# A change to a kernel

A Trainium2 kernel in Tile. Each change is traced through the code before it is run; then its result is given, and at the end why.

## The inputs

From the reference program:

~~~python
D_MODEL = 1024
BATCH = 1
SEQ = 1024
DEPTH = 1
DEC_BATCH = 8
DEC_SEQ = 8
PAST_LEN = 8192
PAGE_SIZE = 128
MIX_WIDTH = D_MODEL // 2
HEAD_SIZE = 64
N_HEADS = MIX_WIDTH // HEAD_SIZE
D_DECAY_LORA = 64
D_AAA_LORA = 64
D_MV_LORA = 32
D_GATE_LORA = 128
POOL_WIDTH = D_MODEL // 2
POOL_WINDOWS = (2, 4, 8, 16)
N_POOL_GROUPS = len(POOL_WINDOWS)
POOL_GROUP = POOL_WIDTH // N_POOL_GROUPS
POOL_BUF = max(POOL_WINDOWS) - 1
D_FF = 4 * D_MODEL
N_BRANCHES = 2
RWKV_COLS = 3 * MIX_WIDTH + D_DECAY_LORA + D_AAA_LORA + D_GATE_LORA
IN_COLS = RWKV_COLS + POOL_WIDTH + N_BRANCHES * D_MODEL
RWKV_SPLITS = (MIX_WIDTH, 2 * MIX_WIDTH, 3 * MIX_WIDTH,
               3 * MIX_WIDTH + D_DECAY_LORA, 3 * MIX_WIDTH + D_DECAY_LORA + D_AAA_LORA)
NORM_EPS = 1e-6
GN_EPS = 64e-5
kernel_name = "rwkv7_pool_gated_hybrid_step"
V_NAMES = ("v0", "v1", "v2")
~~~

The reference program's inputs, by name, type and shape:

~~~text
x_prompt: float32 [1, 1024, 1024]
x_sample: float32 [8, 8, 1024]
state_shift: float32 [1, 8, 1792]
state_pool: float32 [1, 8, 15, 512]
state_wkv: float32 [1, 8, 8, 64, 64]
c_prompt: float32 [1, 1024]
c_sample: float32 [8, 1024]
w_ada_mix: float32 [1, 1024, 3072]
b_ada_mix: float32 [1, 3072]
norm_mix: float32 [1, 1024]
w_in: float32 [1, 1024, 4352]
mu_shift: float32 [1, 1792]
w0: float32 [1, 512]
w2: float32 [1, 64, 512]
a0: float32 [1, 512]
a2: float32 [1, 64, 512]
g2: float32 [1, 128, 512]
v0: float32 [0, 512]
v1: float32 [0, 512, 32]
v2: float32 [0, 32, 512]
k_k: float32 [1, 512]
k_a: float32 [1, 512]
r_k: float32 [1, 8, 64]
ln_w: float32 [1, 512]
ln_b: float32 [1, 512]
pool_w: float32 [1, 4, 128, 128]
pool_scale: float32 [1, 512]
w_br_rwkv: float32 [1, 512, 1024]
w_br_pool: float32 [1, 512, 1024]
w_out: float32 [1, 1024, 1024]
w_ada_mlp: float32 [1, 1024, 3072]
b_ada_mlp: float32 [1, 3072]
norm_mlp: float32 [1, 1024]
w_ff1: float32 [1, 1024, 4096]
w_ff2: float32 [1, 4096, 1024]
norm_final: float32 [1024]
~~~

## The kernel

This version passes the check below. Parts that the changes do not touch are left out, as marked.

~~~python
import heapq
import math
from contextlib import ExitStack
import numpy as np
import concourse.bass as bass
import concourse.tile as tile
from concourse import mybir
F32 = mybir.dt.float32
F32R = mybir.dt.float32r
BF16 = mybir.dt.bfloat16
AF = mybir.ActivationFunctionType
ALU = mybir.AluOpType
AX = mybir.AxisListType
PSUM = bass.MemoryType.PSUM
DRAM = bass.MemoryType.DRAM
P = 128
# ... lines 17 to 20 left out
NT = NPR + NSEQ * TS
CH = [(0, 364), (364, 362), (726, 362)]
WINS = (2, 4, 8, 16)
HC = 0.5 * math.exp(-0.5)
NORM_EPS = 1e-6
GN_EPS = 64e-5
KK_EPS = 1e-12
PC = {}
_n = 0
for _name, _w in (("mu", 14), ("w0", 4), ("a0", 4), ("k_k", 4), ("k_a", 4), ("r_k", 4), ("ln_w", 4), ("ln_b", 4),
                  ("pool_scale", 4), ("norm_mix", 8), ("norm_mlp", 8), ("norm_final", 8), ("b_mix", 24), ("b_mlp", 24)):
    PC[_name] = _n
    _n += _w
NPAR = _n
# ... lines 35 to 41 stand in the diff
def const_table():
    t = np.zeros((P, NKC), np.float32)
    def put(name, a):
        o, w = KC[name]
        t[:, o:o + w] = a
    r = np.arange(P)[:, None]
    put("ident", np.eye(P))
    put("bones", (r // 64) == (np.arange(P)[None] // 64))
    i = r % 64
    j = np.arange(64)[None]
    put("strict", i < j)
    put("incl", i <= j)
    put("strict8", (i < j) & (i // 8 == j // 8))
    put("incl8", (i <= j) & (i // 8 == j // 8))
    put("qm", (i // 8) == np.arange(8)[None])
    put("icnt", 1.0 / (np.arange(16)[None] + 1.0))
    t[:, KC["one0"][0]] = 1.0
    put("par", (r % 2) == np.arange(2)[None])
    j = np.arange(32)[None]
    put("m16", (r % 32 < 16) & (j >= 16))
# ... lines 62 to 67 stand in the diff
    OVER = {"vector": 80, "scalar": 95}
    def __init__(self, pace):
        self.pace, self.on = pace, False
        self.busy = {"vector": [], "scalar": [], "gpsimd": [], "sync": []}
        self.seen, self.slots, self.table = {}, {}, 0
        self.ledger = Ledger()
        self.line = None
    def row(self, tc):
        for line in self.line.values():
            for a, b in zip(line, line[1:]):
                tc.add_manual_dep(b, a.name, mybir.DependencyInfo(mybir.DependencyClass.NoSync, mybir.DependencyReason.DATA), reason="order")
        self.line = None
    def region(self, ap):
        w = ap.ap[0][0] or 1
        p0, lo = ap.offset // w, ap.offset % w
        return p0, p0 + ap.ap[0][1], lo, lo + sum(st * (n - 1) for st, n in ap.ap[1:]) + 1
    def touch(self, ap, reads):
        p0, p1, lo, hi = self.region(ap)
        t = self.slots.get(ap.tensor.name, (0.0,))[0]
        for (a, b, c, d), x in self.seen.get(ap.tensor.name, {}).items():
            if a < p1 and p0 < b and c < hi and lo < d:
# ... lines 89 to 118 left out
    def op(self, eng, name, a, kw):
        aps = [x for x in list(a) + list(kw.values()) if hasattr(x, "tensor")]
        out, ins = aps[0], aps[1:]
        n = math.prod(out.shape[1:])
        if "dma" in name:
            t = max([self.pace.t, self.touch(out, False)] + [self.touch(x, True) for x in ins])
            t += 2000 + out.shape[0] * n * 4 / 220 if out.shape[0] <= P else 4000
        else:
            m = max([n] + [math.prod(x.shape[1:]) for x in ins])
# ... lines 128 to 134 left out
            elif name == "reciprocal":
# ... lines 136 to 149 left out
class Ledger:
# ... lines 151 to 155 left out
    def begin(self):
        self.base = {k: len(names) for k, (_, names) in self.ring.items()}
    def tile(self, name, key, bufs):
        self.home[name] = key
        self.ring.setdefault(key, (bufs, []))[1].append(name)
    def cost(self, eng, op, out, ins, a):
        n = math.prod(out.shape[1:])
        m = max([n] + [math.prod(x.shape[1:]) for x in ins])
        full = [x for x in ins if math.prod(x.shape[1:]) > 1]
# ... lines 165 to 171 left out
        if op == "reciprocal":
            return 100 + 6.3 * n
        if op == "transpose":
            return 711 * n / 512 if out.shape[0] == 64 or bass.MemoryType.PSUM in str(ins[0].space) else 1080
# ... lines 176 to 181 left out
        if len(out.shape) == 2 and ins and len(ins[0].shape) == 4 and n < 460 and ins[0].shape[2] == ins[0].shape[3]:
# ... lines 183 to 186 left out
    def product(self, shape, n, dtype):
        if dtype == F32R:
            return n / 2.4 + 14
        if shape == (32, 32):
            return 22
        if max(shape) <= 64:
# ... lines 193 to 198 stand in the diff
    def region(self, ap):
        w = ap.ap[0][0] or 1
        p0, lo = ap.offset // w, ap.offset % w
        return w, p0, p0 + ap.ap[0][1], lo, lo + sum(st * (n - 1) for st, n in ap.ap[1:]) + 1
    def add(self, eng, ins, ns, out, reads, extra=0):
        i, before = len(self.ops), set()
# ... lines 205 to 217 left out
        self.ops.append((eng, ins, ns, before, [x for x in names if x in self.home], extra))
    def schedule(self):
# ... lines 220 to 222 left out
        left, after, follow = [0] * n, [[] for _ in range(n)], [[] for _ in range(n)]
        for i, (eng, _, _, before, _, _) in enumerate(ops):
# ... lines 225 to 229 left out
        for key, (bufs, names) in self.ring.items():
# ... lines 231 to 235 left out
            place.update((x, base + k - bufs) for k, x in enumerate(new))
            for x, y in zip(new, new[1:]):
# ... lines 238 to 268 left out
        for _ in range(n):
            while True:
                best = None
                if stands and left[stands[-1]] == -1:
                    i = stands[-1]
                    t, _ = clear(i)
# ... lines 275 to 287 left out
            _, _, ns, _, names, extra = ops[i]
# ... lines 289 to 357 left out
    def tile(self, *a, **kw):
        t = self.pool.tile(*a, **kw)
        if kw.get("tag"):
            self.c.ledger.tile(t.tensor.name, (id(self), kw["tag"]), kw["bufs"])
        if self.c.on and kw.get("tag") and kw["tag"] not in self.free:
            self.c.new(kw["tag"], kw["bufs"], t)
        return t
class Need:
    def __init__(self, k, aps, banks, wait, spare, slack):
        self.k, self.aps, self.banks, self.wait, self.spare, self.slack = k, aps, banks, wait, spare, slack
# ... lines 368 to 371 left out
class Room:
    wait = 0
# ... lines 374 to 379 left out
class Either:
# ... lines 381 to 389 left out
    def wait(self):
        return min([getattr(x[1], "wait", 0) for x in self.live if self.ok(x[1])] or [0])
    def __call__(self):
        return any(self.ok(x[1]) for x in self.live)
class Pace:
# ... lines 395 to 397 left out
    def run(self, back, fore=(), until=lambda: False):
# ... lines 399 to 401 left out
        while (live or busy) and not until():
            for i in sorted(live):
                r = live[i]
                if r() if callable(r) else r <= self.t:
                    since.setdefault(i, self.t)
                    if busy and not idle and not self.split() and self.t - since[i] < getattr(r, "wait", 0):
# ... lines 408 to 430 left out
class Job:
    def __init__(self, halves, begin=None, chunks=None, tags=("mm", "mm", "mm"), after=None, xs=None):
        self.halves, self.begin, self.chunks, self.tags, self.after, self.xs = halves, begin, chunks or CH, tags, after, xs
        self.hold, self.late = None, False
class Unit:
    def __init__(self, w, go, after=None):
        self.w, self.go, self.after = w, go, after
class K:
    def __init__(self, tc, io):
# ... lines 440 to 445 left out
        self.mode = None
# ... lines 447 to 450 left out
    def nm(self, s):
        self.n += 1
        return f"{s}_{self.n}"
    def par(self, name, b=0):
        c = PC[name] + b
        return self.part[:, c:c + 1]
    def kc(self, name):
        o, w = KC[name]
        return self.kct[:, o:o + w]
    def mm(self, out, lhsT, rhs, share=1.0, **kw):
        n, mode = math.prod(rhs.shape[1:]), tuple(32 if v <= 32 else 64 if v <= 64 else 128 for v in (lhsT.shape[0], math.prod(lhsT.shape[1:])))
        was = self.mode
        if mode != was:
            self.pace.t += 150 if self.clocks.on else 200
        self.mode = mode
        if self.clocks.on:
            self.pace.t = max(self.pace.t, self.clocks.ready(lhsT, rhs), self.clocks.touch(out, False) if kw.get("start") else 0.0)
        self.pace.t += n / 2.4 + 14 if rhs.dtype == F32R else self.took(n, mode) * share
        self.product(out, lhsT, rhs)
        r = self.nc.tensor.matmul(out, lhsT, rhs, **kw)
        if self.clocks.on:
            ledger = self.clocks.ledger
            ledger.add("tensor", r.ins, ledger.product(mode, n, rhs.dtype), out, [lhsT, rhs], 92 if mode != was else 0)
        return r
    def took(self, n, mode):
        if not self.clocks.on:
# ... lines 477 to 482 stand in the diff
    def product(self, out, *ins):
        if self.clocks.on:
            for x in ins:
                self.clocks.note(x, self.pace.t, True)
# ... lines 487 to 489 left out
    def need(self, *aps, banks=("w",), wait=1000, spare=300, slack=0):
        return Need(self, aps, banks, wait, spare, slack)
    def tr(self, out, in_, ident):
        if self.mode != (P, P):
            self.pace.t += 150 if self.clocks.on else 200
        self.mode = (P, P)
        if self.clocks.on:
            self.pace.t = max(self.pace.t, self.clocks.ready(in_), self.clocks.touch(out, False))
        ns = 2 * math.prod(ident.shape[1:]) / 2.4 + 3
# ... lines 499 to 510 left out
        hi = wp.tile([P, 512], F32R, tag="whi" + x, bufs=WB[1], name=self.nm("whi"))
        lo = wp.tile([P, 512], F32R, tag="wlo" + x, bufs=WB[1], name=self.nm("wlo"))
# ... lines 513 to 519 left out
        hi, lo = t[:, 0:512], t[:, 512:1024]
        nc.scalar.activation(hi, raw, AF.Copy)
        nc.vector.tensor_tensor(lo, raw, hi.bitcast(F32), op=ALU.subtract)
        return [(hi[:, q * 128:(q + 1) * 128], lo[:, q * 128:(q + 1) * 128]) for q in range(4)]
    def mm3(self, ps, w, xh, xl, first, last, **kw):
        self.mm(ps, w[0], xh, start=first, stop=False, **kw)
        self.mm(ps, w[0], xl, start=False, stop=False, **kw)
        self.mm(ps, w[1], xh, start=False, stop=last, **kw)
    def ps(self, tag):
        return self.pp.tile([P, 512], F32, tag=tag, bufs=self.pb[tag], name=self.nm(tag))
    def stream(self, jobs, order=None):
        flat = order or [(j, h) for j in jobs for h in range(len(j.halves) if isinstance(j, Job) else 1)]
        heavy = [k for k, (j, h, *qs) in enumerate(flat) if isinstance(j, Unit) or isinstance(j, Job) and (not qs or qs[0] == 0)]
        W = {}
        def load():
            if heavy:
                j, h = flat[heavy.pop(0)][:2]
                w = j.w if isinstance(j, Unit) else j.halves[h]
                W[id(j), h] = w() if callable(w) else self.weights(w)
        for _ in range(4 if self.deep else 2):
            load()
        return self.products(flat, W, load)
    def products(self, flat, W, load):
        for j, h, *qs in flat:
# ... lines 544 to 552 left out
            if h == 0 and (not qs or qs[0] == 0):
                if not j.hold:
                    j.consume = j.begin()
                j.pss = [self.ps(t) for _, t in zip(j.chunks, j.tags)]
# ... lines 557 to 591 left out
    def row(self, pool, tag, bufs, dt=F32, w=NT):
        return pool.tile([P, w], dt, tag=tag, bufs=bufs, name=self.nm(tag))
    def wt(self, over=None, dt=F32):
        t = self.row(self.p1, "wt", 5, dt)
        if over is not None and self.clocks.on:
            self.clocks.slots[t.tensor.name] = (self.clocks.last(over.tensor.name),)
        return t
# ... lines 599 to 605 left out
        nc.scalar.activation(th, c, AF.Tanh, scale=0.5)
        nc.vector.scalar_tensor_tensor(th, th, 1.0, c, op0=ALU.add, op1=ALU.mult)
        nc.vector.tensor_scalar(th, th, 0.5, None, op0=ALU.mult)
    def ada_part(self, name, g, tile_of, sb, dst, bias, blocks, gap, turn=2000, lead=0):
        nc = self.nc
        ps = self.ps("wc")
        for k2 in range(4):
# ... lines 613 to 618 left out
            for i in range(2):
                for h in range(2):
                    q = 64 * i + 32 * h
                    self.mm(ps[q:q + 32, :], self.sT[:, 2 * k2 + i, :], ws[i][:, h * 512:(h + 1) * 512], start=k2 == 0, stop=k2 == 3, tile_position=(0, q))
# ... lines 623 to 629 left out
        for i in range(4):
            self.mm(po[:, i * 18:(i + 1) * 18], sb[:, i * 128:(i + 1) * 128], self.kc("sel"), start=True, stop=True)
        b0, step = blocks[0], blocks[1] - blocks[0]
        pick = lambda t: t.rearrange("p (g h b) q -> p g h b q", h=2, b=4)[:, b0 // 8] if step == 4 else t.rearrange("p (h b) q -> p h b q", b=8)[:, 0:2, b0:b0 + 4]
        bb = pick(self.part[:, PC[bias]:PC[bias] + 24].unsqueeze(2))
# ... lines 635 to 641 left out
    def stats(self, po, t, blocks, first, last):
        for i, b in enumerate(blocks):
            m = len(blocks) if first and i == 0 else 1
            self.mm(po[:, i:i + m], t[:, b:b + 128], self.kc("one0")[:, :m], start=first and i == 0, stop=last and i == len(blocks) - 1)
    def rms(self, po, col, blocks, out, pool, gap=2000, tag="wc"):
        nc = self.nc
        k = len(blocks)
        r = self.cp.tile([P, 16], F32, tag="rt", bufs=2, name=self.nm("rt"))[:, :k]
        nc.scalar.activation(r, po[:, col:col + k], AF.Sqrt, bias=self.eps[:, 0:1], scale=1.0 / D)
        nc.vector.reciprocal(r, r)
        R = self.row(pool, "R", 1, w=(2 if pool is self.p2 else 9) * 128).rearrange("p (b j) -> p b j", j=128)
        nc.vector.tensor_copy(R[:, :k, :], r.unsqueeze(2).to_broadcast([P, k, 128]))
        yield gap
        for i in range(0, k, 4):
            m = min(4, k - i)
            ps = self.ps(tag)
            for j in range(m):
                self.tr(ps[:, j * 128:(j + 1) * 128], R[:, i + j, :], self.kc("ident"))
# ... lines 660 to 668 left out
    def spread(self, acc, tmp, out):
        nc, n = self.nc, acc.shape[1]
        hi, lo = (tmp[:, i * HALF:i * HALF + n] for i in range(2))
        self.halves(acc, hi, lo)
        yield 5000
        for c in range(0, n, HALF // 2):
            m = min(HALF // 2, n - c)
            ps = self.ps("wc")
            for i, x in enumerate((hi, lo)):
                self.mm(ps[:, :m], self.ones, x[:, c:c + m], start=i == 0, stop=i == 1)
            self.rinv(ps, m, out[:, c:c + m], 1.0 / D, 0)
    def rinv(self, ps, n, out, scale, eps):
        nc = self.nc
        nc.scalar.activation(out, ps[:, :n], AF.Sqrt, bias=self.eps[:, eps:eps + 1], scale=scale)
        for a in range(0, n, 182):
            nc.vector.reciprocal(out[:, a:min(a + 182, n)], out[:, a:min(a + 182, n)])
    def inv(self, ps, n, out, scale, eps):
        nc = self.nc
# ... lines 687 to 692 stand in the diff
    def sums(self, hi, lo):
        ps = self.ps("w")[:, :hi.shape[1]]
        for i, x in enumerate((hi, lo)):
            self.mm(ps, self.bones, x, start=i == 0, stop=i == 1)
        return ps
    def modulate(self, h, xn, g, am, kb, c0=0, n=NT, o=0):
        nc = self.nc
        m = min(n, NPR - c0)
        nc.scalar.activation(h[:, c0 - o:c0 - o + m], xn[:, c0 - o:c0 - o + m], AF.Identity, bias=am[:, kb, 0:1], scale=g[:, kb, 0:1])
# ... lines 702 to 706 left out
    def start(self, st, order):
        nc, io = self.nc, self.io
        self.am = self.cp.tile([P, 24, 9], F32, name="am")
        g = self.cp.tile([P, 8, 9], F32, name="g1")
# ... lines 711 to 715 left out
        pr, sa, N4 = slice(0, NPR), slice(NPR, NT), NT // 4
        warm = st.tile([P, 1], F32, name="warm")
        nc.scalar.activation(warm, self.eps[:, 0:1], AF.Sqrt)
        po = self.ps("w")
        xs = []
        for kb in range(8):
            x = self.row(st, "x", 8)
            nc.sync.dma_start(x, io["xT"][kb])
            xs.append(x)
            sq = self.row(st, "sq", 3)
            nc.scalar.activation(sq, x, AF.Square)
            nc.gpsimd.tensor_copy(smp[:, kb], x[:, sa])
            for i in range(4):
                self.mm(po[32 * i:32 * i + 32, :N4], even[:, :32], sq[:, i * N4:(i + 1) * N4], start=kb == 0, stop=kb == 7, tile_position=(0, 32 * i))
# ... lines 730 to 740 left out
        rb = self.row(st, "rb", 1)
        nc.scalar.activation(r, po[:, :N4], AF.Sqrt, bias=self.eps[:, 0:1], scale=32.0 / D)
        nc.vector.reciprocal(r, r)
        for i in range(4):
            ps = self.ps("mm")
            self.mm(ps[:, :N4], even[32 * i:32 * i + 32, :], r[32 * i:32 * i + 32, :], start=True, stop=True, tile_position=(32 * i, 0))
            c = slice(i * N4, (i + 1) * N4)
# ... lines 748 to 755 left out
        for i in range(2):
            ks = slice(4 * i, 4 * i + 4)
            nc.gpsimd.tensor_tensor(smp[:, ks], smp[:, ks], rb[:, sa].unsqueeze(1).to_broadcast([P, 4, 64]), op=ALU.mult)
        def scale(i):
            self.mod_scale(g, self.am, "norm_mix", 4 * i, 4 * i + 4)
        def sample(a, b):
            ks = slice(a, b)
# ... lines 763 to 766 left out
        def rows(kb):
            x, h, hi, lo = xs[kb], self.row(st, "h", 2)[:, pr], self.hh[kb], self.hl[kb]
# ... lines 769 to 779 left out
        for _ in go:
# ... lines 781 to 813 left out
        S = {}
# ... lines 815 to 847 left out
        S = {}
# ... lines 849 to 851 left out
        return Job(self.w_in(b), begin, after=lambda: nc.sync.dma_start(dst, S["th"][:, :NT]), xs=self.hx_rows)
    def pool_cols(self, g):
        nc = self.nc
        S = {}
# ... lines 856 to 868 left out
        def after():
# ... lines 870 to 876 left out
            A, B = self.row(self.pxp, "d", 1, w=PXW), S["B"]
# ... lines 878 to 888 left out
            nc.vector.tensor_tensor(zf[:, :f], s[:, 15:15 + f], self.kc("icnt")[:, :f], op=ALU.mult)
# ... lines 890 to 901 left out
    def pools(self):
        nc = self.nc
        self.pl = {}
        for g in range(4):
# ... lines 906 to 909 left out
            for c0, n in CH:
                m = min(n, NPR - c0)
                yield self.need(z[:, c0:c0 + m], plw, zs, wait=0, spare=6000)
# ... lines 913 to 916 left out
                sc = self.par("pool_scale", g)
                nc.scalar.activation(hi[:, c0:c0 + n], ps[:, :n], AF.Copy, scale=sc)
# ... lines 919 to 922 left out
    def front(self, f):
        nc, io = self.nc, self.io
        fs = slice(f * 128, (f + 1) * 128)
# ... lines 926 to 928 left out
        yield X(12)
        wa = self.wt()
        nc.sync.dma_start(wa, self.d_x[12])
        yield X(4 + f)
        k, kk = self.wt(), self.wt()
# ... lines 934 to 946 stand in the diff
            self.mm(ps[:, :n], w2a2[0:64, :], wa[0:64, c0:c0 + n], start=True, stop=True)
            nc.scalar.activation(t1[:, c0:c0 + n], ps[:, :n], AF.Tanh, bias=self.hp[:, f:f + 1], scale=0.5)
# ... lines 949 to 954 stand in the diff
        e = self.row(self.p1, "e", 1, w=1112)
        ev = e[:, :1040].rearrange("p (c j) -> p c j", j=65)
        es = e[:, 1040:1112].rearrange("p (c j) -> p c j", j=9)
        nc.gpsimd.memset(ev[:, :, 0], 1.0)
        nc.gpsimd.memset(es[:, :, 0], 1.0)
        end = self.sm.tile([P, 24], F32, tag="end", bufs=2, name=self.nm("end"))
        bk = self.p1.tile([P, NC, 2, 64], F32, tag="bk", bufs=1, name=self.nm("bk"))
        if f:
            yield lambda: ("c", f - 1, 0) in self.done
        for c0, n in FH:
            s, cs = slice(c0, c0 + n), slice(c0 // 64, (c0 + n) // 64)
            t, a, x = t1[:, s], tha[:, s], k[:, s]
            yield self.room()
            nc.vector.tensor_scalar(t, t, 1.0, None, op0=ALU.add)
            nc.vector.tensor_tensor_scan(t, self.kscan[:, :n], t, 0.0, ALU.mult, ALU.add)
            m = min(n, NPR - c0)
            nc.scalar.activation(ev[:, c0 // 64:(c0 + m) // 64, 1:65], cut(t1[:, c0:c0 + m]), AF.Exp, scale=-HC)
            if m < n:
# ... lines 973 to 979 stand in the diff
            nc.vector.tensor_tensor(cut(x), cut(x), g, op=ALU.mult)
            nc.vector.scalar_tensor_tensor(a, a, 1.0, kk[:, s], op0=ALU.add, op1=ALU.mult)
            for h, hs in enumerate(HB):
                yield self.room()
                nc.vector.tensor_tensor(bk[hs, cs, h, :], cut(x[hs]), cut(t[hs]), op=ALU.mult)
                nc.vector.scalar_tensor_tensor(bk[hs, cs, 1 - h, :], cut(a[hs]), 0.5, cut(t[hs]), op0=ALU.mult, op1=ALU.mult)
            if c0 == 0:
                yield self.room()
                self.cur = dict(bk=bk, end=end, kk=kk, r=r, ev=ev, es=es, z=self.z, qs={})
# ... lines 989 to 993 left out
        nc.vector.scalar_tensor_tensor(k, r, self.par("r_k", f), k, op0=ALU.mult, op1=ALU.mult)
        q = [self.wt(x, F32R) for x in (t1, tha)]
        self.halves(k, *q)
        v = self.wt(k)
        nc.sync.dma_start(v, self.d_x[8 + f])
        self.cur.update(q=q, v=v)
    def ra(self, d, u):
        nc, kk, r, ev, es = self.nc, d["kk"], d["r"], d["ev"], d["es"]
        C = 8 if u < 2 else 1
        cs = slice(8 * u, 8 * u + C)
        ra = self.p1.tile([P, C, 2, 64], F32, tag=f"ra{C}", bufs=2 if u < 2 else 1, name=self.nm("ra"))
        d["qs"][u] = dict(ra=ra)
        if u < 2:
            nc.vector.scalar_tensor_tensor(ra[:, :, 1, :], cut(kk[:, :NPR])[:, cs], -1.0, ev[:, cs, 0:64], op0=ALU.mult, op1=ALU.mult)
            nc.vector.tensor_tensor(ra[:, :, 0, :], cut(r[:, :NPR])[:, cs], ev[:, cs, 1:65], op=ALU.mult)
        else:
            nc.vector.scalar_tensor_tensor(cut8(ra[:, 0, 1, :]), cut8(kk[:, NPR:NT]), -1.0, es[:, :, 0:8], op0=ALU.mult, op1=ALU.mult)
# ... lines 1011 to 1017 left out
    def bonus(self, f, d):
        nc, (hi, lo), v, bv = self.nc, d["q"], d["v"], self.wt(d["kk"])
        for c0, n in CH:
            s = slice(c0, c0 + n)
            yield self.need(hi[:, s], lo[:, s], wait=0)
            nc.vector.tensor_tensor(bv[:, s], self.sums(hi[:, s], lo[:, s]), v[:, s], op=ALU.mult)
        nc.sync.dma_start(self.d_bv[f], bv)
    def unit(self, f, d, u):
        nc = self.nc
        bk, end, v, ad, ao = (d[k] for k in ("bk", "end", "v", "ad", "ao"))
        ident = self.kc("ident")
        prompt = u < 2
        c0, C = 8 * u, 8 if prompt else 1
        cs = slice(c0, c0 + C)
# ... lines 1032 to 1035 left out
        tl = lambda tag, shape, n=2: self.p1.tile([P, C] + shape, F32, tag=f"{tag}{C}", bufs=n if prompt else 1, name=self.nm(tag))
# ... lines 1037 to 1039 left out
        if prompt:
            at = Q["at"] = tl("at", [2, 64])
            ak = at[:, :, 1, :]
            rest = [uv[hs, :, 1 - h, :] for h, hs in enumerate(HB)]
            for h, hs in enumerate(HB):
                self.swap(rest[h], cut(self.d_x[8 + f][hs, c0 * 64:(c0 + C) * 64]))
            strict, incl = self.kc("strict"), self.kc("incl")
        else:
            strict, incl = self.kc("strict8"), self.kc("incl8")
            ak = Q["ak"] = tl("ak", [64])
        for a in range(0, C, 4):
            m = min(4, C - a)
            us = slice(a, a + m)
            cu = slice(c0 + a, c0 + a + m)
            yield self.need(bk[:, cu], ra[:, us], banks=("w", "w"))
            pss = [self.ps("w") for _ in HB]
# ... lines 1056 to 1083 left out
        ps = self.ps("w")
# ... lines 1085 to 1096 left out
        for a in range(0, C, 4):
            m = min(4, C - a)
            yield self.need(bh[:, a:a + m], wait=0, spare=900, slack=600)
# ... lines 1100 to 1122 left out
        nc.vector.tensor_tensor(cut32(n16), ad[:, :16, :], self.kc("m16").unsqueeze(1).to_broadcast([P, 16, 32]), op=ALU.mult)
# ... lines 1124 to 1126 left out
        at, prod, tt = layer(self.hv()), self.hv(), self.tt
# ... lines 1128 to 1149 left out
    def level(self, d):
# ... lines 1151 to 1153 left out
        at = lambda ps, g, c: ps[g, c * 32:(c + 1) * 32]
        tp = lambda g: dict(start=True, stop=True, tile_position=(g.start, g.start))
        yield self.need(n16, xd)
        ps = self.ps("w")
# ... lines 1158 to 1161 left out
        nc.vector.tensor_tensor(nd, cut32(ps), self.kc("i32").unsqueeze(1).to_broadcast([P, 16, 32]), op=ALU.add)
        yield self.need(nd, zd)
        ps = self.ps("w")
# ... lines 1165 to 1174 left out
        ps = self.ps("w")
        for c in range(16):
            for os in HB:
                lo = slice(os.start, os.start + 32)
                self.mm(ps[os.start + 32:os.start + 64, c * 32:(c + 1) * 32], ao[lo, c, :], x32[lo, c, :], start=True, stop=True,
                        tile_position=(os.start, os.start + 32))
# ... lines 1181 to 1185 left out
        ps = self.ps("w")
        for c in range(16):
            for os in HB:
                hi = slice(os.start + 32, os.start + 64)
                self.mm(ps[os.start:os.start + 32, c * 32:(c + 1) * 32], pt[hi, c, :], z[hi, c, 32:64], start=True, stop=True,
                        tile_position=(os.start + 32, os.start))
# ... lines 1192 to 1194 left out
    def affine(self, f, d):
        nc, z = self.nc, d["z"]
        def first(u, share=1.0):
            Q = d["qs"][u]
            uv, at = Q["uv"], Q["at"]
            pss = [self.ps("w") for _ in range(2)]
# ... lines 1201 to 1211 left out
        def second(u, tag="w", share=1.0):
            Q = d["qs"][u]
            ab, ra, w = Q["ab"], Q["ra"], Q["at"][:, :, 0, :]
            pss = [self.ps(tag) for _ in range(2)]
            for i in range(8):
                for h, hs in enumerate(HB):
                    os = HB[1 - h]
                    self.mm(pss[i // 4][hs, i % 4 * 128:(i % 4 + 1) * 128], w[os, i, :], ab[os, i, h, :], share=share, start=True, stop=True,
                            tile_position=(os.start, hs.start))
# ... lines 1221 to 1232 left out
        yield self.need(z, A[0], banks=("w", "w"))
# ... lines 1234 to 1244 left out
        yield self.need(A[1], B[1], banks=("w", "w"))
        beside(second(1))
        self.done.add(("s", f, 1))
    def chain(self, f, d):
        nc = self.nc
        end = d["end"]
        S = None
        for u in range(2):
# ... lines 1253 to 1261 left out
            for i in range(8):
                c = 8 * u + i
                at = slice(i * 64, (i + 1) * 64)
                S1 = self.sm.tile([P, 64], F32, tag="S", bufs=3, name=self.nm("S"))
                if S is None:
                    nc.vector.tensor_copy(S1, pn[:, at])
                else:
                    for hs in HB:
                        self.mm(pn[hs, at], ra[hs, i, 1, :], S[hs, :], start=False, stop=True, skip_group_check=True)
                    for hs, os in zip(HB, HB[::-1]):
                        self.mm(py[os, at], S[hs, :], ra[hs, i, 0, :], share=0.2, start=False, stop=True, skip_group_check=True,
                                tile_position=(hs.start, os.start))
                    nc.vector.scalar_tensor_tensor(S1, S, end[:, c:c + 1], pn[:, at], op0=ALU.mult, op1=ALU.add)
                S = S1
                if i < 7:
                    yield self.need(S, banks=(), wait=LS[f], spare=700)
# ... lines 1278 to 1289 left out
    def sample(self, f, d):
# ... lines 1291 to 1297 left out
        qm = self.kc("qm")
        um = iv()
        x, x2 = (sm.tile([P, 64], F32, tag="xs", bufs=2, name=self.nm("x")) for _ in range(2))
        yield self.need(ak, uv, s0, ra, banks=("w", "w"))
        px, ps = self.ps("w"), self.ps("w")
        for h, hs in enumerate(HB):
            os = HB[1 - h]
            self.mm(px[os, 0:64], ak[hs, 0, :], uv[hs, 0, h, :], start=True, stop=True, tile_position=(hs.start, os.start))
        for h, hs in enumerate(HB):
            os = HB[1 - h]
            self.mm(ps[os, :], ra[hs, 0, 1, :], s0[hs, :], start=True, stop=True, tile_position=(hs.start, os.start))
        nc.scalar.activation(x2, px[:, 0:64], AF.Copy)
        nc.vector.tensor_tensor(qv(um), qv(ps), qm.unsqueeze(2).to_broadcast([P, 8, 64]), op=ALU.mult)
        nc.vector.tensor_reduce(x, um.rearrange("p (q v) -> p v q", v=64), axis=AX.X, op=ALU.add)
        nc.gpsimd.tensor_tensor(x, x, x2, op=ALU.add)
        yield self.need(x, z)
# ... lines 1314 to 1316 left out
        for h, os in enumerate((HB[1], HB[0])):
            nc.scalar.activation(uv[os, 0, h, :], px[os, 0:64], AF.Copy)
        yield self.need(uv, ab, s0)
        py = self.ps("w")
        for h, hs in enumerate(HB):
# ... lines 1322 to 1332 left out
        for h in range(2):
            um = iv()
            nc.vector.tensor_tensor(qv(um), uv[:, 0, h, :].unsqueeze(1).to_broadcast([P, 8, 64]),
                                    qm.unsqueeze(2).to_broadcast([P, 8, 64]), op=ALU.mult)
            ums.append(um)
        yield self.need(*ums)
        pn = self.ps("w")
        for h, hs in enumerate(HB):
# ... lines 1341 to 1344 left out
    def post(self, f):
        nc = self.nc
        fs = slice(f * 128, (f + 1) * 128)
# ... lines 1348 to 1350 left out
        else:
            y = self.wt()
            nc.sync.dma_start(y, self.d_y[f])
        def gate(*over):
            g2 = self.sm.tile([P, P], F32, tag="sw", bufs=2, name=self.nm("sw"))
            nc.sync.dma_start(g2, self.io["g2"][:, fs])
            sg, bv = (self.wt(x) for x in over)
            nc.sync.dma_start(sg, self.d_x[13])
            nc.sync.dma_start(bv, self.d_bv[f])
            for c0, n in CH:
                yield self.need(g2, sg[:, c0:c0 + n], wait=0)
# ... lines 1362 to 1365 left out
        if last:
            bv, sg = yield from gate(*self.held[:2])
            sq = self.wt(self.held[2])
        else:
            sq = self.wt()
        def piece(c0, n):
            s = slice(c0, c0 + n)
            yield self.need(y[:, s], wait=0)
            ps = self.ps("w")
            self.mm(ps[:, :n], self.kc("bones"), y[:, s], start=True, stop=True)
# ... lines 1376 to 1390 stand in the diff
            for i in range(2):
                self.orr[i][3] = self.row(self.hx, "hx", 16, F32R)
            hi, lo = self.orr[0][3], self.orr[1][3]
            for c0, n in CH:
                s = slice(c0, c0 + n)
                nc.scalar.activation(hi[:, s], y[:, s], AF.Copy)
                nc.vector.tensor_tensor(lo[:, s], y[:, s], hi[:, s].bitcast(F32), op=ALU.subtract)
        else:
            hi, lo = (self.row(self.p1, "wt", 5, F32R) for _ in range(2))
            for c0, n in CH:
                self.halves(y[:, c0:c0 + n], hi[:, c0:c0 + n], lo[:, c0:c0 + n])
            for c0, n in CH:
                s = slice(c0, c0 + n)
# ... lines 1404 to 1419 stand in the diff
            nc.vector.tensor_tensor(y, y, bv, op=ALU.add)
            nc.vector.tensor_tensor(y, y, sg, op=ALU.mult)
            hi, lo = (self.row(self.p1, "wt", 5, F32R) for _ in range(2))
            self.halves(y, hi, lo)
            self.held = sg, y, hi
# ... lines 1425 to 1427 left out
    def heads(self):
        for f in range(4):
# ... lines 1430 to 1435 left out
            if f == 3:
                self.y3 = self.wt()
# ... lines 1438 to 1448 left out
    def ada_fill(self):
        wt = lambda: self.wt()[:, :1024]
        asb = self.wt()[:, :512]
        yield from self.ada_part("w_ada_mix", 2, wt, asb, self.am, "b_mix", (16, 20), 5000)
# ... lines 1453 to 1470 left out
    def run(self):
        tc, nc, io = self.tc, self.nc, self.io
        with ExitStack() as ctx:
            self.cp = ctx.enter_context(tc.tile_pool(name="cp", bufs=1))
# ... lines 1475 to 1481 left out
            self.d_t = [scratch(f"d_t{i}_", 8) for i in range(7)]
            self.pp, self.pb = Pool(self.clocks, ctx.enter_context(tc.tile_pool(name="pp", bufs=2, space=PSUM))), {"mm": 4, "w": 2, "wc": 2}
            self.part = self.cp.tile([P, NPAR], F32, name="part")
            nc.gpsimd.dma_start(self.part, io["par"])
# ... lines 1486 to 1493 stand in the diff
                nc.vector.tensor_scalar(self.hp[:, 4 * i:4 * i + 4], self.part[:, PC[nme]:PC[nme] + 4], 0.5, None, op0=ALU.mult)
            nc.vector.tensor_scalar(self.hp[:, 12:16], self.hp[:, 8:12], -1.0, 1.0, op0=ALU.mult, op1=ALU.add)
            self.mu1 = self.cp.tile([P, 14], F32, name="mu1")
            nc.vector.tensor_scalar(self.mu1, self.part[:, PC["mu"]:PC["mu"] + 14], -1.0, 1.0, op0=ALU.mult, op1=ALU.add)
            self.sst = self.cp.tile([P, 14, 8], F32, name="sst")
            nc.gpsimd.dma_start(self.sst, io["sst"])
            self.ns = self.cp.tile([P, 14, 9], F32, name="ns")
            self.aq = self.cp.tile([P, 24, 9], F32, name="aq")
            self.ada_load()
            self.hh, self.hl = [], []
            for _ in range(8):
                self.hh.append(self.row(self.hx, "hx", 16, F32R))
                self.hl.append(self.row(self.hx, "hx", 16, F32R))
# ... lines 1507 to 1512 left out
    def iv(self):
        return self.p1.tile([P, 32, 32], F32, tag="iv", bufs=2, name=self.nm("iv"))
    def hv(self):
        return self.p1.tile([P, 512], F32, tag="hv", bufs=3, name=self.nm("hv"))
    def phase1(self, ctx):
# ... lines 1518 to 1521 left out
        def sigm(t):
            nc.scalar.activation(t, t, AF.Tanh, scale=0.5)
# ... lines 1524 to 1536 left out
        with ExitStack() as cs:
            st = cs.enter_context(tc.tile_pool(name="st", bufs=1))
            back = self.start(st, order)
        self.sm = Pool(self.clocks, ctx.enter_context(tc.tile_pool(name="sm", bufs=1)))
        self.p1 = Pool(self.clocks, ctx.enter_context(tc.tile_pool(name="p1", bufs=1)))
# ... lines 1542 to 1546 left out
        self.bones = sm.tile([P, P], F32R, name="bones")
        nc.gpsimd.tensor_copy(self.bones, self.kc("bones"))
# ... lines 1549 to 1555 left out
        self.orr = [[None] * 4 for _ in range(2)]
        self.clocks.on = True
        self.clocks.ledger.begin()
        self.pace.split = lambda: self.mode != (P, P)
        self.pace.run(back, [self.chains(), self.heads(), self.pools(), self.or_rows()])
        self.clocks.on = False
# ... lines 1562 to 1585 left out
        S = {}
# ... lines 1587 to 1596 left out
    def pair(self, src, hi, lo, eng=None):
        self.nc.scalar.activation(hi, src, AF.Copy)
        (eng or self.nc.vector).tensor_tensor(lo, src, hi.bitcast(F32), op=ALU.subtract)
        return [(hi[:, q * 128:(q + 1) * 128], lo[:, q * 128:(q + 1) * 128]) for q in range(4)]
    def phase2(self):
# ... lines 1602 to 1739 left out
        def go(xs, banks, start, stop):
            def run(w):
                pss = banks()
# ... lines 1743 to 1749 left out
        def ff1_pair(j, early=False, rest=False):
            S, A, b11 = {}, {}, self.d_t[B11][j // 2][:, H2[j % 2]]
            s1 = self.d_x[8 + j // 2][:, H2[j % 2]] if early or rest else None
            put = lambda o, src: nc.sync.dma_start(self.d_t[o][j // 2][:, H2[j % 2]], src)
# ... lines 1754 to 1784 left out
            def banks(k):
# ... lines 1786 to 1796 left out
            def sq(t):
# ... lines 1798 to 1902 left out
        def ask(i, g, m, new):
# ... lines 1904 to 1906 left out
            need = {5: ((0, 1), (1, 1)), 3: ((0, 0), (1, 0)), 1: ((0, 0),), 6: ((0, 0),), 7: ((0, 0), (0, 1)), 4: ((1, 1),), 2: ((1, 0),)}[i]
# ... lines 1908 to 1948 left out
        def ff2_unit(n, g, m):
            i = stages[n][0]
            chain = i in (3, 6, 7, 4)
            def banks():
                if g == 0 and not chain:
                    ACC[m] = [self.ps(("mm", "mm", "w", "wc")[m]) for _ in cs]
# ... lines 1955 to 1975 left out
        def last_units():
            out = []
            for ci, (c0, n) in enumerate(FCH[1:]):
                for m in range(4):
                    for g in range(4):
# ... lines 1981 to 1992 left out
                        def wt(ci=ci, m=m, g=g):
                            if m < 2:
                                return ff2_w(2, g, m)()
                            if ci == 0:
                                keep[m, g] = ff2_w(2, g, m, HX)()
                            return keep[m, g]
                        out.append((Unit(wt, run, after), 0))
            return out
        def norm3():
            for gi, (c0, n) in enumerate(FCH):
# ... lines 2003 to 2007 left out
                acc, rb = w0[:, :n], w0[:, HALF:HALF + n]
                order = (4, 5, 6, 7, 0, 1, 2, 3)
                for k, m in enumerate(order):
# ... lines 2011 to 2030 left out
                for m in (3, 7, 0, 1, 2, 4, 5, 6):
                    x = self.xr[m][:, c0:c0 + n]
                    nc.vector.scalar_tensor_tensor(x, x, self.par("norm_final", m), rb, op0=ALU.mult, op1=ALU.mult)
# ... lines 2034 to 2036 left out
        def wait(k):
# ... lines 2038 to 2046 left out
        U = lambda j: [(j, h) for h in range(len(j.halves))]
# ... lines 2048 to 2055 left out
        order += [(wait(("h2", 0)), 0)]
        for j in range(0, NE, 2):
            order += [(u, 0) for us in zip(ff1_pair(j, early=True), ff1_pair(j + 1, early=True)) for u in us]
        order += [(wait(("h2", 1)), 0)]
# ... lines 2060 to 2071 left out
    def residual(self, x, gt):
        nc = self.nc
        def consume(c0, n, ps):
            m = min(n, NPR - c0)
            nc.vector.scalar_tensor_tensor(x[:, c0:c0 + m], ps[:, :m], gt[:, 0:1], x[:, c0:c0 + m], op0=ALU.mult, op1=ALU.add)
            if m < n:
                t = self.p2.tile([P, 64], F32, tag="rs", bufs=2, name=self.nm("rs"))
                nc.vector.tensor_tensor(t.rearrange("p (q t) -> p q t", t=8), ps[:, m:n].rearrange("p (q t) -> p q t", t=8),
                                        gt[:, 1:9].unsqueeze(2).to_broadcast([P, 8, 8]), op=ALU.mult)
# ... lines 2081 to 2086 stand in the diff
        return x[0][:, c0:c0 + n] if c0 < HALF else x[1][:, c0 - HALF:c0 - HALF + n]
    return x[:, c0:c0 + n]
def cut(t):
    return t.rearrange("p (c j) -> p c j", j=64)
def cut32(t):
# ... lines 2092 to 2094 left out
HB = (slice(0, 64), slice(64, 128))
PXW = 1097
NC = 17
FH = [(0, 512), (512, 576)]
FP = [(0, 512), (512, 288), (800, 288)]
# ... lines 2100 to 2102 left out
FCH = [(HALF, HALF), (0, 288), (288, 256)]
_OUTS = [("o_y", (8, P, NT)), ("o_ns", (P, 14, 9)), ("o_np", (P, 4, 9, 15)), ("o_wp", (4, P, 64)), ("o_ws", (4, P, 512))]
def _pack(a):
    c = np.ascontiguousarray
    f = lambda w, m: c(w.reshape(-1, P, m, P).transpose(2, 1, 0, 3).reshape(m, P, -1))
    am = a["w_ada_mix"][0].reshape(8, P, 3 * D)
    x = np.concatenate([a["x_prompt"].reshape(NPR, D), a["x_sample"].reshape(NSEQ * TS, D)])
    cc = np.concatenate([a["c_prompt"], a["c_sample"]])
    rows = [a["mu_shift"], a["w0"], a["a0"], a["k_k"], a["k_a"], a["r_k"], a["ln_w"], a["ln_b"], a["pool_scale"],
            a["norm_mix"], a["norm_mlp"], a["norm_final"], a["b_ada_mix"], a["b_ada_mlp"]]
    par = np.concatenate([r.reshape(-1, P) for r in rows])
    br = np.concatenate([a["w_br_rwkv"][0], a["w_br_pool"][0]])
    ff2 = a["w_ff2"][0].reshape(8, 4, P, 4, 2, P).transpose(0, 3, 2, 4, 1, 5).reshape(8, 4, P, 1024)
    return {
        "xT": c(x.T.reshape(8, P, NT)),
        "cT": c(cc.T.reshape(8, P, 9).transpose(1, 0, 2)),
        "par": c(par.T),
        "kc": const_table(),
        "w_ada_mix": c(np.concatenate([am[..., 0:512], am[..., 1024:1536], am[..., 512:1024], am[..., 1536:2048], am[..., 2048:]],
# ... lines 2122 to 2128 left out
        "w2a2": c(np.concatenate([a["w2"][0], a["a2"][0]])),
# ... lines 2130 to 2135 left out
def _unpack(o):
    c = np.ascontiguousarray
# ... lines 2138 to 2144 left out
def build(arrays):
# ... lines 2146 to 2148 left out
    for name, a in arrays.items():
        io[name] = nc.dram_tensor(f"in_{name}", a.shape, mybir.dt.from_np(a.dtype), kind="ExternalInput").ap()
    for name, shape in _OUTS:
        io[name] = nc.dram_tensor(name, shape, F32, kind="ExternalOutput").ap()
# ... lines 2153 to 2155 left out
def kernel(**inputs):
    from concourse.bass_utils import run_bass_kernel_spmd as _run
    arrays = _pack({k: np.asarray(v) for k, v in inputs.items()})
    nc = build(arrays)
    r = _run(nc, [{f"in_{k}": v for k, v in arrays.items()}], core_ids=[0])
    return _unpack({n: np.asarray(r.results[0][n]) for n, _ in _OUTS})
~~~

## The check

Each version is built for the chip and then run in the instruction-level simulator with its race detector on. The run must end, and the outputs must be finite and agree with the reference within bounds. A version can fail by a data race, a semaphore race, a deadlock, NaN or inf, wrong values, a read of memory that it has not written, or a refusal by the build. The simulator fills memory that was never written with NaN and refuses most reads of bytes that still belong to an earlier tile. Tile gives a tile its slot at its first write; tiles of one tag take their slots in the order in which the code first writes them, while other ready work may be reordered; a deadlock over slots is found when the kernel is built.

## Change 1, to the kernel above

~~~diff
--- before.py
+++ after.py
@@ -35,7 +35,7 @@
 KC = {}
 _n = 0
 for _name, _w in (("ident", 128), ("bones", 128), ("strict", 64), ("incl", 64), ("strict8", 64), ("incl8", 64),
-                  ("qm", 8), ("icnt", 16), ("one0", 9), ("par", 2), ("m16", 32), ("i32", 32), ("sel", 18)):
+                  ("qm", 8), ("icnt", 16), ("one0", 9), ("par", 2), ("m16", 32), ("i32", 32), ("sel", 18), ("fan", 128)):
     KC[_name] = (_n, _w)
     _n += _w
 NKC = _n
@@ -62,6 +62,7 @@
     put("i32", (r % 32) == j)
     j = np.arange(18)[None]
     put("sel", (r // 32 % 2 == j // 9) & (r % 32 == j % 9))
+    put("fan", (r % 32 < 16) == (np.arange(P)[None] < 64))
     return t
 class Clocks:
     TABLE = {AF.Sqrt: 1, AF.Exp: 2, AF.Tanh: 2}
@@ -193,6 +194,8 @@
             return max(58, 0.78 * n + 11)
         if shape == (128, 32):
             return 0.47 * n
+        if shape == (32, 128):
+            return max(58, 0.68 * n)
         if shape == (128, 128):
             return max(207, 1.62 * n + 60)
         return max(58, 1.05 * n)
@@ -477,6 +480,8 @@
             return max(n / 0.6 * min(mode) / 128, 30) + 3
         if mode == (64, 128):
             return n + 10
+        if 32 in mode and P in mode:
+            return max(40, 0.6 * n)
         if mode == (64, 64):
             return 170 if n < 16 else 2 * n if n > 256 else 40 + n / 2
         return 20 if mode == (32, 32) else n / 0.6 + 5 if min(mode) > 32 else n / 1.2
@@ -687,6 +692,18 @@
         nc.scalar.activation(out, ps[:, :n], AF.Identity, bias=self.eps[:, eps:eps + 1], scale=scale)
         for a in range(0, n, 182):
             nc.vector.reciprocal(out[:, a:min(a + 182, n)], out[:, a:min(a + 182, n)])
+    def strips(self, x, scale, eps):
+        nc, n = self.nc, x.shape[1] // 4
+        ps = self.ps("w")
+        for i in range(4):
+            self.mm(ps[32 * i:32 * i + 32, :n], self.kc("bones")[:, 48:80], x[:, i * n:(i + 1) * n], start=True, stop=True, tile_position=(0, 32 * i))
+        r = x[:, :n]
+        nc.scalar.activation(r, ps[:, :n], AF.Sqrt, bias=self.eps[:, eps:eps + 1], scale=256.0 * scale)
+        nc.vector.reciprocal(r, r)
+        return r
+    def wide(self, ps, r, i, o=0):
+        q = slice(32 * i, 32 * i + 32)
+        self.mm(ps[:, o:o + r.shape[1]], self.kc("fan")[q], r[q], start=True, stop=True, tile_position=(32 * i, 0))
     def halves(self, src, hi, lo):
         self.nc.scalar.activation(hi, src, AF.Copy)
         self.nc.vector.tensor_tensor(lo, src, hi.bitcast(F32), op=ALU.subtract)
@@ -934,13 +951,9 @@
         nc.sync.dma_start(k, self.d_x[4 + f])
         for c0, n in FH:
             nc.scalar.activation(kk[:, c0:c0 + n], k[:, c0:c0 + n], AF.Square, scale=self.par("k_k", f))
-        hi, lo = (self.row(self.p1, "wt", 5, F32R) for _ in range(2))
-        for c0, n in FH:
-            self.halves(kk[:, c0:c0 + n], hi[:, c0:c0 + n], lo[:, c0:c0 + n])
-        for c0, n in FP:
-            yield self.need(hi[:, c0:c0 + n], lo[:, c0:c0 + n], wait=0)
-            self.rinv(self.sums(hi[:, c0:c0 + n], lo[:, c0:c0 + n]), n, kk[:, c0:c0 + n], 1.0, 1)
-        t1, tha = self.wt(hi), self.wt(lo)
+        yield self.need(kk, wait=0)
+        n2 = self.strips(kk, 1.0, 3)
+        t1, tha = self.wt(), self.wt()
         for c0, n in FP:
             yield self.need(wa, w2a2, banks=("w", "w"))
             ps = self.ps("w")
@@ -949,6 +962,14 @@
             ps = self.ps("w")
             self.mm(ps[:, :n], w2a2[64:128, :], wa[64:128, c0:c0 + n], start=True, stop=True)
             nc.scalar.activation(tha[:, c0:c0 + n], ps[:, :n], AF.Tanh, bias=self.hp[:, 4 + f:5 + f], scale=0.5)
+        for i in (3, 1):
+            yield self.need(n2, banks=("w", "w"), wait=0)
+            pss = [self.ps("w")[:, :HALF // 2] for _ in range(2)]
+            for j, ps in zip((i, i - 1), pss):
+                self.wide(ps, n2, j)
+            for j, ps in zip((i, i - 1), pss):
+                s = slice(j * HALF // 2, (j + 1) * HALF // 2)
+                nc.vector.scalar_tensor_tensor(kk[:, s], k[:, s], self.par("k_k", f), ps, op0=ALU.mult, op1=ALU.mult)
         yield X(f)
         r = self.wt(wa)
         nc.sync.dma_start(r, self.d_x[f])
@@ -973,7 +994,6 @@
                 nc.scalar.activation(es[:, :, 1:9], cut8(t1[:, NPR:NT]), AF.Exp, scale=-HC)
             nc.scalar.activation(t, t, AF.Exp, scale=HC)
             yield self.room()
-            nc.vector.scalar_tensor_tensor(kk[:, s], x, self.par("k_k", f), kk[:, s], op0=ALU.mult, op1=ALU.mult)
             g = bk[:, cs, 0, :]
             nc.vector.tensor_scalar(g, cut(a), self.hp[:, 8 + f:9 + f], self.hp[:, 12 + f:13 + f], op0=ALU.mult, op1=ALU.add)
             yield self.room()
@@ -1376,15 +1396,17 @@
             nc.vector.scalar_tensor_tensor(y[:, s], ps[:, :n], -1.0 / 64, y[:, s], op0=ALU.mult, op1=ALU.add)
             nc.scalar.activation(sq[:, s], y[:, s], AF.Square)
             yield self.need(sq[:, s], wait=0)
+            r = self.strips(sq[:, s], 1.0 / 64, 4)
+            yield self.need(r, wait=0)
             ps = self.ps("w")
-            self.mm(ps[:, :n], self.kc("bones"), sq[:, s], start=True, stop=True)
-            self.rinv(ps, n, sq[:, s], 1.0 / 64, 2)
-            nc.vector.tensor_tensor(y[:, s], y[:, s], sq[:, s], op=ALU.mult)
+            for i in range(4):
+                self.wide(ps, r, i, i * n // 4)
+            nc.vector.tensor_tensor(y[:, s], y[:, s], ps[:, :n], op=ALU.mult)
             nc.scalar.activation(y[:, s], y[:, s], AF.Identity, bias=self.par("ln_b", f), scale=self.par("ln_w", f))
             nc.vector.tensor_tensor(y[:, s], y[:, s], bv[:, s], op=ALU.add)
             nc.vector.tensor_tensor(y[:, s], y[:, s], sg[:, s], op=ALU.mult)
         if last:
-            for i, (c0, n) in enumerate(CH):
+            for i, (c0, n) in enumerate(LCH):
                 yield lambda: ("c", 3, min(i, 1)) in self.done
                 yield from piece(c0, n)
             yield lambda: "op" in self.done
@@ -1404,16 +1426,15 @@
                 yield self.need(hi[:, s], lo[:, s], wait=0)
                 nc.vector.scalar_tensor_tensor(y[:, s], self.sums(hi[:, s], lo[:, s]), -1.0 / 64, y[:, s], op0=ALU.mult, op1=ALU.add)
                 nc.scalar.activation(sq[:, s], y[:, s], AF.Square)
-                self.halves(sq[:, s], hi[:, s], lo[:, s])
-            yield self.need(hi, lo, wait=0)
-            for c0, n in CH:
-                s = slice(c0, c0 + n)
-                yield self.need(hi[:, s], lo[:, s], wait=0)
-                self.inv(self.sums(hi[:, s], lo[:, s]), n, sq[:, s], 1.0 / 64, 2)
-            nc.scalar.activation(sq, sq, AF.Sqrt)
-            for c0, n in CH:
-                s = slice(c0, c0 + n)
-                nc.vector.tensor_tensor(y[:, s], y[:, s], sq[:, s], op=ALU.mult)
+            yield self.need(sq, wait=0)
+            r = self.strips(sq, 1.0 / 64, 4)
+            for i in (0, 2):
+                yield self.need(r, banks=("w", "w"), wait=0)
+                for j in (i, i + 1):
+                    ps, s = self.ps("w")[:, :HALF // 2], slice(j * HALF // 2, (j + 1) * HALF // 2)
+                    self.wide(ps, r, j)
+                    nc.vector.tensor_tensor(y[:, s], y[:, s], ps, op=ALU.mult)
+                s = slice(i * HALF // 2, (i + 2) * HALF // 2)
                 nc.scalar.activation(y[:, s], y[:, s], AF.Identity, bias=self.par("ln_b", f), scale=self.par("ln_w", f))
             yield self.need(y[:, 0:1], banks=(), wait=0)
             bv, sg = yield from gate(sq, hi)
@@ -1486,8 +1507,8 @@
             self.clocks.line = {"vector": [], "scalar": []}
             self.kct = self.cp.tile([P, NKC], F32, name="kct")
             nc.gpsimd.dma_start(self.kct, io["kc"])
-            self.eps = self.cp.tile([P, 3], F32, name="eps")
-            for i, v in enumerate((NORM_EPS, KK_EPS, GN_EPS)):
+            self.eps = self.cp.tile([P, 5], F32, name="eps")
+            for i, v in enumerate((NORM_EPS, KK_EPS, GN_EPS, 256 * KK_EPS, 256 * GN_EPS)):
                 nc.gpsimd.memset(self.eps[:, i:i + 1], v)
             self.hp = self.cp.tile([P, 16], F32, name="hp")
             for i, nme in enumerate(("w0", "a0", "k_a")):
@@ -2081,6 +2102,7 @@
                 nc.gpsimd.tensor_tensor(x[:, NPR:NT], x[:, NPR:NT], t, op=ALU.add)
         return consume
 HALF = NT // 2
+LCH = [(0, 364), (364, 364), (728, 360)]
 Q2 = [(0, HALF // 2), (HALF // 2, HALF // 2)]
 def col(x, c0, n):
     if isinstance(x, (tuple, list)):
~~~

### Trace

1. The hunks, in order.
- `KC`, `const_table`: new constant "fan", 128 columns of `kct`.
- `Ledger.product`, `took`: cost numbers only.
- New `strips`: four column-tile matmuls into one "w" PSUM tile, then Sqrt and reciprocal into `x[:, :n]`. New `wide`: one row-tile matmul of 32 rows with `tile_position=(32 * i, 0)`.
- `front`: `hi`/`lo` ("wt") and `rinv` give way to `strips(kk, 1.0, 3)`. A loop over `(3, 1)` rebuilds `kk` from two "w" tiles. The old `kk` multiply in the FH loop is removed.
- `post.piece`: `strips(sq[:, s], 1/64, 4)`, then four `wide` calls into one `ps`. `LCH` replaces `CH`.
- `post`, non-last branch: `strips(sq, ...)`, then one "w" tile per `wide`.
- `eps` grows to 5 columns; `LCH` is defined.

2. Sizes. NT = 1024 + 8·8 = 1088, HALF = 544, HALF // 2 = 272 = 1088 // 4. The LCH pieces end at 364, 728 and 1088, and their quarters are 91, 91 and 90. Each is exact, so `x.shape[1] // 4` drops no column. A "w" tile is `[P, 512]` fp32, 2 KiB per partition, one bank, with `"w": 2` slots.

3. Arithmetic of `strips`. `bones[r, c]` is 1 when `r // 64 == c // 64`. Columns 48..63 sum head 0 (partitions 0..63) and columns 64..79 sum head 1. So in quadrant i, partitions 32i..32i+15 hold head 0's sum over column quarter i, and 32i+16..32i+31 hold head 1's. The activation gives sqrt(256·scale·S + 256·eps) = 16·sqrt(scale·S + eps), using `eps` column 3 (`256 * KK_EPS`) or 4 (`256 * GN_EPS`). The memset loop writes all five columns under `self.eps`. After the reciprocal, r = 1/(16·sqrt(...)).

4. Arithmetic of `wide`. `fan[r, c] = (r % 32 < 16) == (c < 64)`. Output partition c < 64 sums the 16 rows that hold head 0's r, and c ≥ 64 sums the 16 rows of head 1. Sixteen equal terms cancel the factor 16, so the result equals the old `rinv` value. The old non-last path took the reciprocal and then Sqrt, which is the same quantity. `put("fan", ...)` fills the columns before `kct` is loaded by DMA.

5. Bank use in `strips`. Do the four matmuls collide in one bank? All four use the full 128 rows, at `tile_position=(0, 32 * i)`, and write `ps[32 * i:32 * i + 32, :n]`: column tiles on disjoint quadrants. The Trainium skill, PSUM — Partial Sum Buffer, states that different column tiles may use one bank at once on disjoint partitions, and that `start` clears bits only on the quadrants written. All 128 partitions are written over `:n` before the Sqrt reads `ps[:, :n]`. The operands are fp32 in SBUF and the column position matches the output's first partition.

6. In-place `r = x[:, :n]`. Matmul 0 reads `x[:, 0:n]`, and ScalarE then overwrites it. The activation reads `ps`, which depends on all four matmuls, and Tile tracks the write-after-read on `x`. The squares in quarter 0 are not needed afterwards.

7. `front`, loop over `(3, 1)`. `n2` is `kk[:, 0:272]`.
- i = 3: j = 3, 2. Two tiles, A and B. `wide` j = 3 uses rows 96..127 into A, and j = 2 uses rows 64..95 into B. The vector writes go to `kk[:, 816:1088]` and `kk[:, 544:816]`, clear of `n2`.
- i = 1: j = 1, 0. Both `wide` calls are written before both multiplies. The write to `kk[:, 0:272]` therefore follows every read of `n2` in program order, and Tile orders it.
Each row tile has its own live tile, hence its own bank. `scalar_tensor_tensor` has one PSUM input, `ps`, while `k` and the pointer scalar are in SBUF at partition 0.

8. The moved multiply. The removed line computed `x * k_k * kk` before `cut(x) *= g`. The new loop reads `k` before the FH loop alters it, so the value is unchanged. The removed line was a VectorE reader of `x` and writer of `kk[:, s]`. The later `scalar_tensor_tensor(a, a, 1.0, kk[:, s])` now depends on the new writes instead.

9. "wt" slots in `front` (5 slots). Before: wa, k, kk, hi, lo, then t1 and tha reused the slots of hi and lo. Now: wa, k, kk, t1, tha are five. `r = self.wt(wa)` is the sixth and needs wa released; wa's last readers are the Tanh matmuls, which come earlier in the code. `over` feeds only the clock model. The "w" tiles in the new loop are each read by a multiply that needs no further slot. Interleaving with `post` and `bonus` is decided in lines 1430 to 1448 and in `Pace`, which are left out.

10. `post`, non-last branch. For i = 0, j = 0 and 1; for i = 2, j = 2 and 3. Each j calls `self.ps("w")` anew. Rows 0..31 go to slot A and rows 32..63 to slot B. For j = 2 the reuse of slot A waits on the release of j = 0's tile, which follows its VectorE read. No two row tiles are in one bank unordered. The Identity slices are 0:544 and 544:1088, the whole row. `r` lives in `sq`, and `gate(sq, hi)` comes after the last `wide`.

11. `post.piece`, f = 3, first piece (c0 = 0, n = 364). `r = sq[:, 0:91]`. Then `ps = self.ps("w")` is taken once, and `self.wide(ps, r, i, i * n // 4)` runs for i = 0..3:
- i = 0: rows 0..31, `ps[:, 0:91]`, tile (0, 0).
- i = 1: rows 32..63, `ps[:, 91:182]`, tile (32, 0).
- i = 2: rows 64..95, `ps[:, 182:273]`, tile (64, 0).
- i = 3: rows 96..127, `ps[:, 273:364]`, tile (96, 0).
`lhsT` is `fan[q]`, 32 × 128, so every output spans all 128 partitions, all four quadrants of the same bank. The middle piece repeats these offsets, and the last piece uses 0, 90, 180, 270 with n = 360.

12. Does anything order those four writes? They stand back to back on TensorE with no other instruction between them. Their column ranges are disjoint, so no data dependency links them, and all their inputs are ready once the reciprocal ends. Tile gives two TensorE instructions queue order only. The Trainium skill, TensorE: Matmul & The Clock Gate, states that matmuls in distinct row groups run concurrently, starting a few nanoseconds apart. The Trainium skill, PSUM — Partial Sum Buffer, states that different row tiles must not access one bank at the same time, that software has to synchronise them, and that such writes raise a collision at four or more fp32 columns. Here each has 91 columns. This is four row tiles writing one bank × quadrant with no semaphore between them: a PSUM bank conflict. The `start` loop in the earlier code, by contrast, takes `self.ps("mm")` per row tile, as do steps 7 and 10.

13. Values in `piece`, apart from the conflict. Each `start=True` clears bits but not data, nothing accumulates, and columns 0:n are all written before `tensor_tensor(y, y, ps[:, :n])` reads them. The dependency `("c", 3, min(i, 1))` now guards columns up to 364, then 728, then 1088; pieces 1 and 2 wait on the same key, so the moved boundary changes no guard.

14. Weighing. Shapes, constants, `eps` columns, in-place writes and the printed slot counts close. A slot deadlock from changed interleaving is possible but nothing printed shows one. The fault in step 12 arises in the first `piece` call of head block 3, on any schedule, since the four `wide` matmuls are issued together into one bank. The forecast is a PSUM bank conflict, counted as a data race; a refusal by the build for the same four matmuls is the less likely form.

Verdict before the run: it fails with a data race (chance of passing: 17 in 100).

### Result

The version failed with a data race.

~~~text
PsumBankConflict: PSUM bank conflict (core 0): PE WRITE(w_1057_7985) and the earlier PE WRITE(w_1057_7985) both use PSUM bank 0, partitions 0-31, and nothing orders them: the earlier instruction is PE instruction #4852 and engine PE is only synchronized with PE instructions through #4830. PSUM collision: two Tensor Engine matmuls from different row tiles (stationary operands at SBUF partitions 0 and 32, tiling mode 32x128) write the same PSUM bank quadrant (partitions 0-127 and 0-127) without ordering. The PE array runs different row tiles of one tiling mode concurrently; on trn2 this is NRT error 1004 (PSUM_COLLISION) at 4 or more fp32 columns per matmul and silently wrong sums at 1-2 columns.
Prior Instruction I-7986 :  PE Matmult wait:S[DVE_49]>=799 out=[dt.float32@w_1057_7985_set:[[512, 128], [1, 91]]] in=[dt.float32@wt_1051_7931_set:[[1088, 32], [1, 91]], dt.float32@kct_181_set+629:[[757, 32], [1, 128]]] start_tensor_calc=True stop_tensor_calc=True tile_size=(32, 128) tile_position=(0, 0) 
Current Instruction I-7987 :  PE Matmult out=[dt.float32@w_1057_7985_set+91:[[512, 128], [1, 91]]] in=[dt.float32@wt_1051_7931_set+34816:[[1088, 32], [1, 91]], dt.float32@kct_181_set+24853:[[757, 32], [1, 128]]] start_tensor_calc=True stop_tensor_calc=True tile_size=(32, 128) tile_position=(32, 0) 
~~~

## Trying a fix

Step 12 found this fault. The message's `w_1057_7985` is the single `ps` of `piece`; I-7986 and I-7987 are its first two `wide` matmuls, tile positions (0, 0) and (32, 0), 91 columns each. Every row tile needs its own PSUM tile.

~~~diff
--- before.py
+++ after.py
@@ -1398,9 +1398,10 @@
             yield self.need(sq[:, s], wait=0)
             r = self.strips(sq[:, s], 1.0 / 64, 4)
-            yield self.need(r, wait=0)
-            ps = self.ps("w")
-            for i in range(4):
-                self.wide(ps, r, i, i * n // 4)
-            nc.vector.tensor_tensor(y[:, s], y[:, s], ps[:, :n], op=ALU.mult)
+            for i in (0, 2):
+                yield self.need(r, banks=("w", "w"), wait=0)
+                for j in (i, i + 1):
+                    ps, q = self.ps("w")[:, :n // 4], slice(c0 + j * n // 4, c0 + (j + 1) * n // 4)
+                    self.wide(ps, r, j)
+                    nc.vector.tensor_tensor(y[:, q], y[:, q], ps, op=ALU.mult)
             nc.scalar.activation(y[:, s], y[:, s], AF.Identity, bias=self.par("ln_b", f), scale=self.par("ln_w", f))
             nc.vector.tensor_tensor(y[:, s], y[:, s], bv[:, s], op=ALU.add)
~~~

Each `wide` gets its own "w" tile, and a slot returns to TensorE only after the VectorE multiply that read it, so no two row tiles meet unordered in one bank. The quarters of 91 or 90 columns cover each piece exactly. The new risk is a changed slot order through `Pace` and `Ledger`, partly left out, or a later fault that the race hid; the non-last branch already uses this pattern, so passing is likely. Chance of passing: 83 in 100.

The patched version passed the check.

The run bears out the cause and finds no later fault on this schedule; the patched version was not run on a chip. The patch cures the fault: row tiles 0 and 1, and 2 and 3, use two slots, and a reused slot waits for its VectorE read. It gives up four `wide` matmuls issued together and one whole-width multiply. "Every row tile needs its own PSUM tile" is too strong: a semaphore between row tiles sharing one also orders them, and in `level`, which passes the check, row tiles at rows 0 and 64 share one tile on different quadrants.

## Why change 1 failed

The rule is the one from the PSUM page cited in step 12: row tiles of one tiling mode may share a bank quadrant only when software orders them, and disjoint columns do not excuse it. Before the change, `piece` wrote each of its PSUM tiles with one 128-row matmul on `bones`, so there were no row tiles to order. A chip would be expected to meet the fault too: the width is above the 4 columns at which that page reports error 1004 (not run on a chip).

The trace in hindsight. Steps 11 and 12 decided it. The doubt in step 14 is settled: the build accepted the failing version and the race detector reported the conflict. Step 9 left the interleaving of "wt" slots to left-out lines. The patch leaves the "wt" requests as they were, and the build of the patched version finds no slot deadlock. The trace named no second fault, and the run of the patched version showed none.

To carry over. When a change adds matmuls whose `tile_position` row differs, list the PSUM tile and quadrants that each one writes. Row tiles of one tiling mode that nothing orders must not write the same bank and quadrant, even when their columns are disjoint: give them separate live tiles, or order them with a semaphore.
